# A change to a kernel

A Trainium2 kernel in Tile. Each change is traced through the code before it is run; then its result is given, and at the end why.

## The inputs

From the reference program:

~~~python
D_MODEL = 1024
BATCH = 1
SEQ = 512
DEPTH = 1
CHUNK = 128
A_GROUPS = 8
A_WIDTH = 1024
A_GROUP_DIM = A_WIDTH // A_GROUPS
N_HEADS = 8
N_KV_HEADS = 2
HEAD_DIM = 128
IDX_HEADS = 8
IDX_DIM = 64
TOPK_MAX = 256
Q_BLOCK = 128
ROPE_THETA = 500000.0
ROT_DIM = HEAD_DIM // 4
IDX_ROT_DIM = IDX_DIM // 4
D_FF = -(-8 * D_MODEL // (3 * 256)) * 256
EPS = 1e-6
NEG_INF = -1e30
IN_SIZES = (A_WIDTH, A_WIDTH, N_HEADS * HEAD_DIM, N_KV_HEADS * HEAD_DIM,
            N_KV_HEADS * HEAD_DIM, IDX_HEADS * IDX_DIM, IDX_DIM, IDX_HEADS,
            D_MODEL, D_MODEL)
IN_COLS = sum(IN_SIZES)
kernel_name = "hybrid_gated_gmlp_dsa_block"
_drawn_inputs = setup_inputs
def setup_inputs(seed: int = 0) -> dict:
    key = jax.random.key(seed)
    ks = jax.random.split(key, 24)
    f32 = jnp.float32
    nrm = lambda k_, shape, scale: jax.random.normal(k_, shape, f32) * scale
    d = D_MODEL
    x = jax.random.normal(ks[0], (BATCH, SEQ, d), f32)
    c = jax.random.normal(ks[1], (BATCH, d), f32)
    offset = jax.random.randint(ks[2], (BATCH, 1), 0, 1024, dtype=jnp.int32)
    positions = offset + jnp.arange(SEQ, dtype=jnp.int32)[None, :]
    return {
        "x": x,
        "c": c,
        "positions": positions,
        "w_ada": nrm(ks[3], (DEPTH, d, 6 * d), 0.5 * d ** -0.5),
        "b_ada": nrm(ks[4], (DEPTH, 6 * d), 0.02),
        "norm1_g": 1.0 + nrm(ks[5], (DEPTH, d), 0.02),
        "w_in": nrm(ks[6], (DEPTH, d, IN_COLS), d ** -0.5),
        "gmlp_ln_g": 1.0 + nrm(ks[7], (DEPTH, A_WIDTH), 0.02),
        "gmlp_ln_b": nrm(ks[8], (DEPTH, A_WIDTH), 0.02),
        "gmlp_w_s": nrm(ks[9], (DEPTH, A_GROUPS, CHUNK, CHUNK), 0.5 * CHUNK ** -0.5),
        "gmlp_b_s": 1.0 + nrm(ks[10], (DEPTH, A_GROUPS, CHUNK), 0.02),
        "idx_k_ln_g": 1.0 + nrm(ks[11], (DEPTH, IDX_DIM), 0.02),
        "idx_k_ln_b": nrm(ks[12], (DEPTH, IDX_DIM), 0.02),
        "w_proj_a": nrm(ks[13], (DEPTH, A_WIDTH, d), A_WIDTH ** -0.5),
        "w_proj_b": nrm(ks[14], (DEPTH, N_HEADS * HEAD_DIM, d), (N_HEADS * HEAD_DIM) ** -0.5),
        "w_out": nrm(ks[15], (DEPTH, d, d), d ** -0.5),
        "norm2_g": 1.0 + nrm(ks[16], (DEPTH, d), 0.02),
        "w_ffn_in": nrm(ks[17], (DEPTH, d, 2 * D_FF), d ** -0.5),
        "w_ffn_out": nrm(ks[18], (DEPTH, D_FF, d), D_FF ** -0.5),
        "final_norm_g": 1.0 + nrm(ks[19], (d,), 0.02),
    }
def setup_inputs(seed=0):
    import zlib
    import numpy as np
    out = dict(_drawn_inputs(seed))
    spreads = {}
    factors = {'b_ada': 2.858,
     'norm1_g': 8.0,
     'gmlp_ln_g': 8.0,
     'gmlp_ln_b': 8.0,
     'gmlp_b_s': 8.0,
     'idx_k_ln_g': 8.0,
     'idx_k_ln_b': 8.0,
     'norm2_g': 8.0,
     'final_norm_g': 2.837}
    for name, (base, spread) in spreads.items():
        noise = np.random.default_rng([zlib.crc32(name.encode()), seed]).standard_normal(out[name].shape)
        drawn = base * np.exp(spread * noise) if base else spread * noise
        out[name] = __import__('jax').numpy.asarray(drawn.astype(out[name].dtype))
    for name, factor in factors.items():
        out[name] = (out[name] * factor).astype(out[name].dtype)
    return out
~~~

## The kernel

This version passes the check below. Parts that the changes do not touch are left out, as marked.

~~~python
import math
from collections import deque
from contextlib import ExitStack
import concourse.bass as bass
import concourse.tile as tile
from concourse import mybir
from concourse._compat import with_exitstack
F32 = mybir.dt.float32
F32R = mybir.dt.float32r
I32 = mybir.dt.int32
AF = mybir.ActivationFunctionType
OP = mybir.AluOpType
AX = mybir.AxisListType
S = 512
D = 1024
DFF = 2816
EPS = 1e-6
MAGIC = 12582912.0
TWO_PI = (6.28125, 0.0019350051879882812, 3.019813448190689e-07, 1.0253131677018246e-11)
FILL = -3.0e38
TAKEN = -3.39e38
NEG = -1e30
@with_exitstack
def block_kernel(ctx: ExitStack, tc: tile.TileContext, x, positions, w_ada, b_ada, w_in,
# ... lines 25 to 27 left out
    T, V, A, P, SY = nc.tensor, nc.vector, nc.scalar, nc.gpsimd, nc.sync
    ctx.enter_context(tc.manual_schedule())
    base = ctx.enter_context(tc.tile_pool(name="base", bufs=1))
    psum = ctx.enter_context(tc.tile_pool(name="psum", bufs=1, space=bass.MemoryType.PSUM))
    x, out = x[0], out[0]
    w_ada, w_in, w_ffn_in, w_ffn_out = w_ada[0], w_in[0], w_ffn_in[0], w_ffn_out[0]
    w_pa, w_pb, w_o = w_proj_a[0], w_proj_b[0], w_out[0]
    def bank(k, name="bank"):
        return psum.tile([128, 512], F32, name=name, tag=f"b{k}", bufs=1)
    def f(ap):
        return ap.bitcast(F32)
    def rows_bcast(vec, n):
        return bass.AP(tensor=vec.tensor, offset=vec.offset, ap=[[0, 128], [1, n]])
    def mm3(o, wl, rl, start, stop, **kw):
        (wh, wlo), (rh, rlo) = wl, rl
        T.matmul(o, wh, rh, start=start, stop=False, **kw)
        T.matmul(o, wh, rlo, start=False, stop=False, **kw)
        T.matmul(o, wlo, rh, start=False, stop=stop, **kw)
    stream, wseq, chunk = [], [], {}
    st = dict(prep=0)
    RAWB = 3
    mrot = [0]
    def add_w(src, kts, c0, n, lo=None, where=None):
        stream.append(dict(kind="w", src=src, kts=kts, c0=c0, n=n, lo=lo or V, where=where))
        wseq.append(len(stream) - 1)
        return len(stream) - 1
    def add_m(dma, fn, early=False, mid=True):
        stream.append(dict(kind="m", fn=fn, dma=dma, early=early, mid=mid and not early))
        return len(stream) - 1
    def issue(i):
# ... lines 58 to 62 left out
        elif e["kind"] == "m" and e["mid"]:
            raw = mid.tile([128, 1024], F32, name="mraw", tag="A2", bufs=1)
        else:
            raw = base.tile([128, 1024], F32, name="raw", tag="raw", bufs=RAWB)
# ... lines 67 to 78 left out
    def prep(i):
# ... lines 80 to 84 left out
        if e["where"] is None:
            hi = base.tile([128, 1024], F32R, name="hi", tag="hi", bufs=3)
            lo = base.tile([128, 1024], F32R, name="lo", tag="lo", bufs=3)
        else:
            t = ffn[0].tile([128, 2, 1024], F32R, name="wx", tag=e["where"], bufs=1)
            hi, lo = t[:, 0], t[:, 1]
        A.activation(hi[:, :m], e["raw"][:, :m], AF.Copy)
        e["lo"].tensor_sub(lo[:, :m], e["raw"][:, :m], f(hi[:, :m]))
        chunk[i] = (e["view"](hi), e["view"](lo))
    def ensure(upto):
        upto = min(upto, len(stream) - 1)
        while True:
            for i in range(st["prep"], min(st["prep"] + 16, len(stream))):
                if "raw" in stream[i]:
                    continue
                if room(i):
                    issue(i)
                elif stream[i]["kind"] == "w" or not stream[i]["mid"]:
                    break
            if st["prep"] > upto:
                break
            prep(st["prep"])
            st["prep"] += 1
    def room(i):
        e = stream[i]
        pend = stream[st["prep"]:i]
        if e["kind"] == "m" and e["early"]:
            return sum(p["kind"] == "m" for p in pend) < 8
        if e["kind"] == "m" and e["mid"]:
            return all(p["kind"] == "w" for p in pend) and len(pend) <= 1
        return sum(p["kind"] == "w" or not (p["early"] or p["mid"]) for p in pend) < RAWB
    def get(i, ahead=2):
        k = wseq.index(i)
        ensure(wseq[min(k + ahead, len(wseq) - 1)])
        return chunk[i]
    cols = base.tile([128, 59], F32, name="cols")
    A.dma_start(cols, small)
# ... lines 122 to 127 left out
    cst = base.tile([128, 256], F32, name="cst")
    ident, triu = cst[:, 0:128], cst[:, 128:256]
    mid_stack = ExitStack()
    mid = mid_stack.enter_context(tc.tile_pool(name="mid", bufs=1))
    ffn = []
    def s2pair(k, dt=F32R, name="s2"):
        return base.tile([128, 2, S], dt, name=f"{name}{k}", tag=f"S2_{k}", bufs=1)
    wa = w_ada.rearrange("(p j) n -> p j n", j=8)
    accw = mid.tile([128, 4, 2, 2, 128], F32, name="accw", tag="P0", bufs=1)
    def mac(o, w, j, first):
        if first:
            V.tensor_scalar(o, w, cs[:, j:j + 1], None, op0=OP.mult)
        else:
            V.scalar_tensor_tensor(o, w, cs[:, j:j + 1], o, op0=OP.mult, op1=OP.add)
    def mod_w(kt):
        ids = []
        for half in range(2):
            def dma(raw, half=half):
                v = raw.rearrange("p (j s n) -> p j s n", j=4, s=2)
                for s in range(2):
                    SY.dma_start(v[:, :, s, :], wa[:, half * 4:half * 4 + 4,
                                 s * D + kt * 128:s * D + (kt + 1) * 128])
            def fn(raw, half=half):
                v = raw.rearrange("p (j s n) -> p j s n", j=4, s=2)
                for j in range(4):
                    mac(accw[:, kt % 4, j % 2], v[:, j], half * 4 + j, half == 0 and j < 2)
                if half:
                    V.tensor_add(accw[:, kt % 4, 0], accw[:, kt % 4, 0], accw[:, kt % 4, 1])
            ids.append(add_m(dma, fn, True))
        return ids
    acc = {}
    def mod_sec(sec):
        for half in range(2):
            for q in range(4):
                def dma(raw, half=half, q=q):
                    v = raw.rearrange("p (j n) -> p j n", j=2)
                    SY.dma_start(v, wa[:, 2 * q:2 * q + 2, sec * D + half * 512:sec * D + (half + 1) * 512])
                def fn(raw, half=half, q=q):
                    if q == 0:
                        acc[sec, half] = base.tile([128, 512], F32, name="acc", tag="acc", bufs=2)
                    v = raw.rearrange("p (j n) -> p j n", j=2)
                    for j in range(2):
                        mac(acc[sec, half], v[:, j], 2 * q + j, q == 0 and j == 0)
                    if q == 3:
                        ah = None
                        if sec in (2, 5):
                            ah = t512("ah", F32R)
                            al = base.tile([128, 512], F32R, name="al", tag="acc", bufs=2)
                            V.tensor_copy(ah, acc[sec, half])
                            V.tensor_sub(al, acc[sec, half], f(ah))
                            acc[sec, half] = al
                        sec_done.append((sec, half, tick[0] + 1, ah))
                yield dma, fn
    def group(src, c0, n=256, K=8, mods=None, pool=False, where=None, nm=1, mraw=True):
        ids = []
        for k0 in range(0, K, 4):
            ids.append(add_w(src, list(range(k0, min(K, k0 + 4))), c0, n,
                             P if pool == 2 or pool and k0 % 8 == 0 else V, where.pop(0) if where else None))
            for _ in range(nm):
                m = next(mods, None) if mods is not None else None
                if m is not None:
                    add_m(*m, mid=mods is mm_ and mraw)
        return ids
    W1M, W1 = [], []
    for kt in range(8):
        W1M.append(mod_w(kt))
        W1.append(add_w(w_in, [kt], ((3072, 256), (3584, 512)), 768, P))
    W_Q = [group(w_in, 2048 + 256 * g) for g in range(2)]
    W_VKI = [add_w(w_in, kts, ((3328, 256), (4096, 72)), 328, P) for kts in ([0, 1, 2], [3, 4, 5], [6, 7])]
    W_Q += [group(w_in, 2048 + 256 * g, pool=g > 2) for g in range(2, 4)]
    def mods_mid():
        for sec in (2, 3, 4):
            yield from mod_sec(sec)
    mm_ = mods_mid()
    W_AV = [group(w_in, 1024 + 256 * g, pool=True) for g in range(4)]
    W_AU = [group(w_in, 256 * g, pool=2) for g in range(4)]
    W_GA, W_PA = [], []
    for g in range(4):
        W_GA.append(group(w_in, 4168 + 256 * g, mods=mm_, pool=2))
        W_PA.append(group(w_pa, 256 * g, mods=mm_, pool=2))
    W_GB = [group(w_in, 5192 + 256 * g, pool=2, mods=mm_, mraw=False) for g in range(4)]
    W_PB = [group(w_pb, 256 * g, pool=True) for g in range(4)]
    W_O = []
    for n_, (g, k0) in enumerate(((0, 0), (1, 0), (2, 0), (0, 4), (1, 4), (2, 4), (3, 0), (3, 4))):
        W_O.append((g, add_w(w_o, list(range(k0, k0 + 4)), 256 * g, 256, P if n_ == 2 else V,
                             f"E{n_ - 3}" if n_ >= 3 else None)))
    mg = mod_sec(5)
    W_F = []
    for g in range(11):
        wh = ["E5", "E6", "E0", "E1"] if g == 0 else None
        mods = mg if g else None
        W_F.append((group(w_ffn_in, 256 * g, mods=mods, where=wh, pool=2 * (g == 0)),
                    group(w_ffn_in, DFF + 256 * g, mods=mods, where=wh)))
    W_FO = [group(w_ffn_out, 256 * g, K=22) for g in range(4)]
    assert next(mm_, None) is None and next(mg, None) is None
    sec_done = []
    tick = [0]
    xt = []
    for i in range(4):
        t = base.tile([128, D], F32, name=f"x{i}", tag=f"X{i}", bufs=1)
        SY.dma_start(t, x[i * 128:(i + 1) * 128, :])
        xt.append(t)
        if i == 0:
            SY.dma_start(cst[:, 0:128], consts[:, 0:128])
        if i in (0, 2):
            issue(W1M[0][i // 2])
    posi = mid.tile([128, 128], I32, name="posi", tag="A0", bufs=1)
    P.dma_start(posi, positions)
    sm = base.tile([128, 64], F32, name="sm")
    mhalf = base.tile([128, 8], F32, name="mhalf")
    ones = mid.tile([128, 128], F32, name="ones", tag="A3", bufs=1)
    onesr = base.tile([128, 128], F32R, name="onesr")
# ... lines 240 to 242 left out
    def t512(name, dt=F32):
        return base.tile([128, 512], dt, name=name, tag="t512", bufs=3)
    def rstd(dst, src, n, scale):
        P.tensor_scalar(dst, src, scale, EPS, op0=OP.mult, op1=OP.add)
        P.tensor_tensor(dst, dst, mhalf[:, :n], op=OP.pow)
    def split(hi, lo, src):
        A.activation(hi, src, AF.Copy)
        V.tensor_sub(lo, src, f(hi))
    R = mid.tile([128, 6, 128], F32, name="ropes", tag="A1", bufs=1)
    posf, ang, nh, nl, t0 = R[:, 0], R[:, 1], R[:, 2], R[:, 3], R[:, 4]
    chain = []
    ch = chain.append
    ch(lambda: V.tensor_copy(posf, posi))
    ch(lambda: V.tensor_scalar(ang, posf, freq, None, op0=OP.mult))
    ch(lambda: V.tensor_scalar(nl, ang, float(1.0 / (2 * math.pi)), MAGIC, op0=OP.mult, op1=OP.add))
    ch(lambda: V.tensor_scalar(nl, nl, -MAGIC, None, op0=OP.add))
    ch(lambda: V.tensor_scalar(nh, nl, MAGIC * 2048.0, None, op0=OP.add))
    ch(lambda: V.tensor_scalar(nh, nh, -MAGIC * 2048.0, None, op0=OP.add))
    ch(lambda: V.tensor_sub(nl, nl, nh))
    for pi, which in ((0, nh), (0, nl), (1, nh), (1, nl), (2, nh), (2, nl), (3, nh)):
        ch(lambda pi=pi, which=which: V.scalar_tensor_tensor(ang, which, -TWO_PI[pi], ang, op0=OP.mult, op1=OP.add))
    for cmp, sgn in ((OP.is_gt, -1.0), (OP.is_lt, 1.0)):
        ch(lambda cmp=cmp, sgn=sgn: V.tensor_scalar(t0, ang, -sgn * math.pi, sgn * 2 * math.pi, op0=cmp, op1=OP.mult))
        ch(lambda: V.tensor_add(ang, ang, t0))
    ch(lambda: V.tensor_scalar(ang, ang, 3.1415925, -3.1415925, op0=OP.min, op1=OP.max))
    ch(lambda: V.scalar_tensor_tensor(nl, ang, -1.0, ang, op0=OP.mult, op1=OP.max))
    ch(lambda: V.tensor_scalar(nl, nl, -1.0, math.pi / 2, op0=OP.mult, op1=OP.add))
    sn = mid.tile([128, 4, 128], F32, name="sn", tag="A2", bufs=1)
    tab = {"i": mid.tile([128, 2, S], F32, name="tab_i", tag="G2", bufs=1),
           "q": mid.tile([128, 2, S], F32, name="tab_q", tag="G3", bufs=1)}
    P.memset(tab["i"][:, 0], 1.0)
    P.memset(tab["i"][:, 1], 0.0)
    def sines():
        A.activation(sn[:, 0:3:2], nl[:, None, :].to_broadcast([128, 2, 128]), AF.Sin)
        A.activation(sn[:, 1], ang, AF.Sin, scale=-1.0)
        A.activation(sn[:, 3], ang, AF.Sin)
    def table_dma(b):
        o = slice(b * 128, (b + 1) * 128)
        for h in range(2):
            SY.dma_start(tab["q"][h * 16:(h + 1) * 16, :, o], sn[b * 32:b * 32 + 16, 2 * h:2 * h + 2, :])
            for q in range(2):
                SY.dma_start(tab["i"][q * 64 + h * 8:q * 64 + h * 8 + 8, :, o],
                            sn[b * 32:b * 32 + 16:2, 2 * h:2 * h + 2, :])
    def run_chain(n):
        for _ in range(n):
            if chain:
                chain.pop(0)()
    junk = mid.tile([128, D], F32, name="junk", tag="P1", bufs=1)
    ss1 = sm[:, 0:4]
    for i in range(4):
        A.activation(junk, xt[i], AF.Square, accum_out=ss1[:, i:i + 1])
        rstd(ss1[:, i:i + 1], ss1[:, i:i + 1], 1, 1.0 / D)
    for b_ in (bsc1, bsc2):
        V.tensor_scalar(b_, b_, 1.0, None, op0=OP.add)
    Gc = base.tile([128, 2, 16], F32, name="Gc")
    gate_b = {1: base.tile([128, D], F32, name="gate1b")}
    P.dma_start(gate_b[1], rows_bcast(b_ada[0, 2 * D:3 * D], D))
    def sec_tasks(flush=False):
        tick[0] += 1
        while sec_done:
            sec, half, t, ah = sec_done[0]
            if t == tick[0] and not flush:
                break
            sec_done.pop(0)
            a = acc[sec, half]
            p = bank(mbank[0], "mod")
            if sec in (2, 5):
                T.matmul(p, onesr, ah, start=True, stop=False)
                T.matmul(p, onesr, a, start=False, stop=True)
                d = gate_b[1 if sec == 2 else 2][:, half * 512:(half + 1) * 512]
                V.tensor_add(d, d, p)
                continue
            for k in range(4):
                T.transpose(p[:, k * 128:(k + 1) * 128], a[:, k * 128:(k + 1) * 128], ident)
            o = slice(half * 4, half * 4 + 4)
            if sec == 3:
                d = Gc[:, 1, 8 + half * 4:12 + half * 4]
                V.tensor_reduce(d, p.rearrange("p (k n) -> p k n", k=4), op=OP.add, axis=AX.X)
                V.tensor_add(d, d, bsh2[:, o])
            else:
                d = Gc[:, 1, half * 4:half * 4 + 4]
                V.tensor_reduce(d, p.rearrange("p (k n) -> p k n", k=4), op=OP.add, axis=AX.X)
                V.tensor_add(d, d, bsc2[:, o])
                V.tensor_mul(d, d, n2c[:, o])
    mbank = [7]
    hT = [(base.tile([128, S], F32R, name=f"h{kt}", tag=f"S1_{kt}", bufs=1),
           base.tile([128, S], F32R, name=f"hl{kt}", tag=f"S1_{8 + kt}", bufs=1)) for kt in range(8)]
    hfs = {}
    def stage_T(kt):
        pm = bank(7, "modT")
        for s in range(2):
            T.transpose(pm[:, s * 128:(s + 1) * 128], accw[:, kt % 4, 0, s], ident)
        pt = bank(6, "xT")
        for i in range(4):
            T.transpose(pt[:, i * 128:(i + 1) * 128], xt[i][:, kt * 128:(kt + 1) * 128], ident)
        return pt, pm
    def stage_E(kt, pt, pm):
        mc = base.tile([128, 2], F32, name="mc", tag="mc", bufs=2)
        V.tensor_reduce(mc, pm[:, 0:256].rearrange("p (s n) -> p s n", s=2), op=OP.add, axis=AX.X)
        g, sh = Gc[:, 0, kt:kt + 1], Gc[:, 0, 8 + kt:9 + kt]
        V.scalar_tensor_tensor(g, mc[:, 1:2], bsc1[:, kt:kt + 1], n1c[:, kt:kt + 1], op0=OP.add, op1=OP.mult)
        V.tensor_add(sh, mc[:, 0:1], bsh1[:, kt:kt + 1])
        A.activation(hT[kt][0], pt, AF.Identity, scale=g, bias=sh)
        hf = hfs[kt] = t512("hf")
        A.activation(hf, pt, AF.Identity, scale=g, bias=sh)
    for i in range(4):
        if i == 0:
            run_chain(14)
        if i % 2 == 0:
            ensure(W1M[0][i // 2])
        V.tensor_scalar(xt[i], xt[i], ss1[:, i:i + 1], None, op0=OP.mult)
    ensure(W1[0])
    stage_E(0, *stage_T(0))
    pk = [bank(4, "k0"), bank(5, "k1")]
    pqi = [bank(i, f"qi{i}") for i in range(4)]
    outs = pk + pqi
    for kt in range(8):
        hi, lo = chunk[W1[kt]]
        if kt < 7:
            ensure(W1M[kt + 1][0])
        P.tensor_sub(hT[kt][1], hfs[kt], f(hT[kt][0]))
        if kt == 0:
            run_chain(100)
        elif kt == 1:
            sines()
            SY.dma_start(cst[:, 128:256], consts[:, 128:256])
        elif 2 <= kt < 6:
            table_dma(kt - 2)
        if kt < 7:
            ensure(W1[kt + 1])
        elif kt == 7:
            ensure(W_Q[0][1])
        wl = [(hi[:, 0, m * 128:(m + 1) * 128], lo[:, 0, m * 128:(m + 1) * 128]) for m in range(6)]
        hh, hl = hT[kt]
        kw = dict(skip_group_check=True)
        for m in range(6):
            T.matmul(outs[m], wl[m][0], hh, start=kt == 0, stop=False, **kw)
            T.matmul(outs[m], wl[m][1], hh, start=False, stop=False, **kw)
            if kt < 7 and m == 4:
                nx = stage_T(kt + 1)
        for m in range(6):
            T.matmul(outs[m], wl[m][0], hl, start=False, stop=kt == 7, **kw)
        if kt < 7:
            stage_E(kt + 1, *nx)
    SW16 = [(p + 16) % 32 for p in range(32)]
    SW8 = [(p + 8) % 16 if p < 16 else p for p in range(32)]
    rp = {}
    def rope_a(key, v, kind, m):
        sh = t512("sh")
        V.stream_shuffle(sh[:m], v, SW16 if kind == "q" else SW8)
        P.tensor_mul(sh[:m], sh[:m], tab[kind][:m, 1])
        V.tensor_mul(v, v, tab[kind][:m, 0])
        rp[key] = (v, sh[:m])
    def rope_b(key):
        v, sh = rp[key]
        V.tensor_add(v, v, sh)
    kf = mid.tile([128, 2, S], F32, name="kf", tag="A0", bufs=1)
    qif = [mid.tile([128, 2, S], F32, name=f"qif{i}", tag=f"G{i}", bufs=1) for i in range(2)]
# ... lines 401 to 403 left out
    for m in range(4):
        A.activation(qif[m // 2][:, m % 2], pqi[m], AF.Copy)
    for e in range(2):
        A.activation(kf[:, e], pk[e], AF.Copy)
    def qi_a(m):
        rope_a(("qi", m), qif[m // 2][:, m % 2], "i", 128)
    def qi_b(m):
        rope_b(("qi", m))
        v = qif[m // 2][:, m % 2]
        e, o = qi_h[m // 2][:, m % 2], qi_l[m // 2][:, m % 2]
        A.activation(e[0:64], v[0:64], AF.Copy)
        A.activation(o[64:128], v[64:128], AF.Copy)
        V.tensor_sub(e[64:128], v[0:64], f(e[0:64]))
        V.tensor_sub(o[0:64], v[64:128], f(o[64:128]))
    k_hi = mid.tile([128, 2, S], F32R, name="k_hi", tag="k_hi", bufs=1)
    k_lo = mid.tile([128, 2, S], F32R, name="k_lo", tag="k_lo", bufs=1)
    def k_a(h):
        rope_a(("k", h), kf[:32, h], "q", 32)
    def k_b(h):
        rope_b(("k", h))
        split(k_hi[:, h], k_lo[:, h], kf[:, h])
    v_hi = mid.tile([128, 4, 256], F32R, name="v_hi", tag="v_hi", bufs=1)
    v_lo = mid.tile([128, 4, 256], F32R, name="v_lo", tag="v_lo", bufs=1)
    kit = mid.tile([128, 4, 64], F32, name="kit", tag="A1", bufs=1)
    kin = mid.tile([128, 4, 128], F32, name="kin", tag="A2", bufs=1)
    wi = mid.tile([128, 4, 8], F32, name="wi")
    bst = mid.tile([128, 4, 24], F32, name="bst")
    mv = mid.tile([128, 4, 2], F32, name="mv")
    rki = sm[:, 8:12]
    def ki_stats():
        for tk in range(4):
            A.activation(kit[:, tk], pv[tk][:, 256:320], AF.Copy)
        for tk in range(4):
            V.bn_stats(bst[:, tk, 0:6], kit[:, tk])
            V.bn_aggr(mv[:, tk], bst[:, tk, 0:6])
        rstd(rki, mv[:, :, 1], 4, 1.0)
        for tk in range(4):
            A.activation(wi[:, tk], pv[tk][:, 320:328], AF.Copy, scale=8 ** -0.5)
            A.activation(v_hi[:, tk], pv[tk][:, :256], AF.Copy)
    def ki_norm():
        for tk in range(4):
            V.tensor_scalar(kin[:, tk].rearrange("p (a n) -> p a n", a=2),
                            kit[:, tk, None, :].to_broadcast([128, 2, 64]), mv[:, tk, 0:1], rki[:, tk:tk + 1],
                            op0=OP.subtract, op1=OP.mult)
        for tk in range(4):
            V.tensor_sub(v_lo[:, tk], pv[tk][:, :256], f(v_hi[:, tk]))
    ki_t = mid.tile([128, 2, S], F32R, name="ki_t", tag="A3", bufs=1)
# ... lines 451 to 453 left out
    def ki_T():
        kp.append(bank(4, "kiT"))
        for tk in range(4):
            T.transpose(kp[0][:, tk * 128:(tk + 1) * 128], kin[:, tk], ident)
    def ki_a():
        p = kp[0]
        kr.append(mid.tile([128, S], F32, name="kr", tag="A1", bufs=1))
        A.activation(kr[0], p, AF.Identity, scale=igc, bias=ibc)
        rope_a("ki", kr[0], "i", 128)
    def ki_b():
        rope_b("ki")
        split(ki_hi, ki_lo, kr[0])
    sco = [mid.tile([128, (i + 1) * 128], F32, name=f"sco{i}", tag=f"sco{i}", bufs=1) for i in range(4)]
# ... lines 467 to 469 left out
    def idx_mm(u):
        i, h = u
        n = (i + 1) * 128
        p = bank(4 + ibank[0] % 4, "idx")
        ibank[0] += 1
        r = slice(64 * (h % 2), 64 * (h % 2) + 64)
        tt = slice(i * 128, (i + 1) * 128)
        m = h // 2
        t = (qi_l if h % 2 else qi_h)[m // 2][:, m % 2, tt]
        T.matmul(p[:, :n], t, ki_hi[:, :n], start=True, stop=False)
        T.matmul(p[:, :n], t[r], ki_lo[r, :n], start=False, stop=True)
        ip[u] = p
    def idx_acc(u):
        i, h = u
        n = (i + 1) * 128
        rl = t512("rl")
        A.activation(rl[:, :n], ip[u][:, :n], AF.Relu, scale=0.125)
        if h == 0:
            P.memset(sco[i], 0.0)
        V.scalar_tensor_tensor(sco[i], rl[:, :n], wi[:, i, h:h + 1], sco[i], op0=OP.mult, op1=OP.add)
        if h == 7:
            causal(i, FILL)
    def causal(i, fill):
        d = sco[i][:, i * 128:(i + 1) * 128]
        P.affine_select(d, d, pattern=[[-1, 128]], compare_op=OP.is_ge, fill=fill, base=0, channel_multiplier=1)
    m8s = {}
    def topk_max():
        for i in (3, 2, 1):
            m8s[i] = base.tile([128, 8], F32, name="m8", tag=f"m8_{i}", bufs=1)
            V.max(m8s[i], sco[i])
    def topk_replace():
        for i in (3, 2, 1):
            V.match_replace(out=sco[i], in_to_replace=m8s[i], in_values=sco[i], imm_value=TAKEN)
    def topk_end(i):
        V.tensor_scalar(sco[i], sco[i], -3.2e38, NEG, op0=OP.is_gt, op1=OP.mult)
# ... lines 505 to 507 left out
    def run_bg(us):
        while bg and us > 0:
            cost, fn = bg.popleft()
            fn()
            us -= cost
    qf = [base.tile([128, 2, S], F32, name=f"qf{g}", tag=f"X{g}", bufs=1) for g in range(4)]
    def opt_b(ids, K, rhs, banks, evac, per_chunk=None, post=None):
        pb = [bank(b, "pb") for b in banks]
        for i in ids:
# ... lines 517 to 530 left out
            sec_tasks()
    def opt_a_mm(o, tk, hi, lo, kts, lhs, K, first=True):
        for j, kt in enumerate(kts):
            a = tuple(t[:, tk * 128:(tk + 1) * 128] for t in lhs[kt])
            mm3(o, a, (hi[:, j], lo[:, j]), kt == 0 and first, kt == K - 1, skip_group_check=True)
    def bank2(k, name):
        return bank(k, name).rearrange("p (a n) -> p a n", a=2)
    GB_ = [0]
    def nbanks():
        GB_[0] ^= 1
        return (0, 1) if GB_[0] else (2, 3)
    iu = [0, 0]
    def idx_accs():
        while iu[1] < iu[0]:
            idx_acc(units[iu[1]])
            iu[1] += 1
    def idx_mms(n):
        while iu[0] < 24 and n:
            idx_mm(units[iu[0]])
            iu[0] += 1
            n -= 1
    def q_rope(m):
        rope_a(("q", m), qf[m // 2][:32, m % 2], "q", 32)
    qstep = [0, 0]
    QT = {0: [lambda: qi_a(0)],
# ... lines 556 to 565 left out
    def q_tasks():
        s = qstep[0]
        qstep[0] += 1
        for fn in QT.get(s, []):
            fn()
        idx_accs()
    def q_post():
        s = qstep[0] - 1
        if s == 7:
            ki_T()
        if s >= 8:
            idx_mms(3)
    def vki():
        pv.extend(bank(b, f"pv{i}") for i, b in enumerate((4, 5, 2, 3)))
        for ci, i in enumerate(W_VKI):
            q_tasks()
            hi, lo = get(i)
            kts = stream[i]["kts"]
            for tk in range(4):
                for j, kt in enumerate(kts):
                    a = tuple(t[:, tk * 128:(tk + 1) * 128] for t in hT[kt])
                    mm3(pv[tk][:, :328], a, (hi[:, j], lo[:, j]), kt == 0, kt == 7)
    def q_evac(g):
        def ev(pb):
            for m in range(2):
                A.activation(qf[g][:, m], pb[m], AF.Copy)
        return ev
    for g in range(4):
        if g == 2:
            vki()
        opt_b(W_Q[g], 8, hT, ((6, 7), (0, 1), (0, 1), (2, 3))[g], q_evac(g), q_tasks, q_post)
    vg = [mid.tile([128, 2, D], F32, name=f"vg{i}", tag=f"P{i}", bufs=1) for i in range(2)]
    lng = mid.tile([128, D], F32, name="lng", tag="G0", bufs=1)
    lnb = mid.tile([128, D], F32, name="lnb", tag="G1", bufs=1)
    ws = mid.tile([128, 8, 128], F32, name="ws", tag="A0", bufs=1)
    P.dma_start(lng, rows_bcast(gmlp_ln_g, D))
    P.dma_start(lnb, rows_bcast(gmlp_ln_b, D))
    P.dma_start(ws, gmlp_w_s)
    late = {}
    def load_bs():
        late["bsb"] = mid.tile([128, 8, 128], F32, name="bsb", tag="G3", bufs=1)
        P.dma_start(late["bsb"], bass.AP(tensor=gmlp_b_s.tensor, offset=gmlp_b_s.offset,
                                         ap=[[0, 128], [128, 8], [1, 128]]))
    def ws_mask():
        late["wmT"] = mid.tile([128, 8, 128], F32, name="wmT", tag="G2", bufs=1)
        V.tensor_tensor(late["wmT"], ws, triu[:, None, :].to_broadcast([128, 8, 128]), op=OP.mult)
    VT = {0: [lambda: q_rope(5), lambda: rope_b(("q", 4))],
          1: [lambda: q_rope(6), lambda: rope_b(("q", 5))],
          2: [lambda: q_rope(7), lambda: rope_b(("q", 6))],
          3: [lambda: rope_b(("q", 7)), load_bs], 6: [ws_mask]}
    for _ in range(16):
# ... lines 617 to 619 left out
        bg.append((0.5, lambda i=i: topk_end(i)))
    mva = mid.tile([128, 4, 2], F32, name="mva")
# ... lines 622 to 642 left out
    def ln_v(tk):
        V.bn_stats(bst[:, tk, 18:24], vg[tk // 2][:, tk % 2, 768:1024])
        V.bn_aggr(mva[:, tk], bst[:, tk])
    def ln_v2(tk):
        v = vg[tk // 2][:, tk % 2]
        V.scalar_tensor_tensor(v, v, mva[:, tk, 0:1], lng, op0=OP.subtract, op1=OP.mult)
        V.scalar_tensor_tensor(v, v, rva[:, tk:tk + 1], lnb, op0=OP.mult, op1=OP.add)
# ... lines 650 to 653 left out
    def mix_mm(m):
        p = mp[m] = bank(4 + mixb[0] % 3, "mix")
        mixb[0] += 1
        for n in range(4):
            T.matmul(p[:, n * 128:(n + 1) * 128], vg[n // 2][:, n % 2, m * 128:(m + 1) * 128], late["wmT"][:, m],
                     start=True, stop=True)
    def mix_ev(m):
        u, p = ub[m], mp[m]
        y = t512("y")
        V.tensor_tensor(y.rearrange("p (a n) -> p a n", a=4), p.rearrange("p (a n) -> p a n", a=4),
                        late["bsb"][:, m, None, :].to_broadcast([128, 4, 128]), op=OP.add)
        V.tensor_mul(y, y, u)
        split(yT[m][0], yT[m][1], y)
    ub = {}
    austep = [0, 0]
    AT = {2: [0], 3: [1], 4: [2, 3], 5: [4], 6: [5], 7: [6], 8: [7]}
    def au_post():
        for m in AT.get(austep[1], []):
            mix_mm(m)
        austep[1] += 1
# ... lines 674 to 694 left out
    def au_evac(g):
        def ev(pb):
            u = mid.tile([128, 2, S], F32, name="u", tag="A1" if g % 2 else "A0", bufs=1)
            for m in range(2):
                A.activation(u[:, m], pb[m], AF.Gelu_apprx_tanh)
                ub[2 * g + m] = u[:, m]
        return ev
# ... lines 702 to 704 left out
    AS = {}
    SCALE = 128 ** -0.5
    def at_split(u):
        i, hp = aun[u]
        qh = mid.tile([128, 2, 128], F32R, name="qh", tag="qh", bufs=2)
        ql = mid.tile([128, 2, 128], F32R, name="ql", tag="ql", bufs=2)
        split(qh, ql, qf[hp][:, :, i * 128:(i + 1) * 128])
        AS["q", u] = (qh, ql)
    part = [mid.tile([128, 4, S], F32, name=f"part{i}", tag=f"P{i}", bufs=1) for i in range(2)]
    sig = {}
    def ga_evac(g):
        def ev(pb):
            sg = sig[g] = mid.tile([128, 2, S], F32, name="sg", tag="A3", bufs=1)
            for m in range(2):
                A.activation(sg[:, m], pb[m], AF.Sigmoid)
        return ev
    def pa_evac(g):
        def ev(pb):
            for m in range(2):
                k = 2 * g + m
                V.tensor_mul(part[k // 4][:, k % 4], pb[m], sig[g][:, m])
        return ev
# ... lines 727 to 729 left out
    gbt = [mid.tile([128, 2, S], F32, name=f"gb{g}", tag=f"G{g}", bufs=1) for g in range(4)]
    S2B = [s2pair(k, F32R, "yb") for k in range(8)]
    yb = [(S2B[m // 2][:, m % 2], S2B[4 + m // 2][:, m % 2]) for m in range(8)]
    def at_qk(u):
        i, hp = aun[u]
        nn = max((i + 1) * 128, 256)
        qh, ql = AS["q", u]
        g = hp // 2
        for e in range(2):
            p = bank(2 + e, "qk")
            mm3(p[:, :nn], (qh[:, e], ql[:, e]), (k_hi[:, g, :nn], k_lo[:, g, :nn]), True, True)
            AS["s", u, e] = p
    def at_soft_a(u):
# ... lines 743 to 746 left out
        else:
            t = mid.tile([128, 2, S], F32, name="pt", tag=f"A{u % 3}", bufs=1)
            pt = [t[:, 0], t[:, 1]]
        mx = base.tile([128, 8], F32, name="mx", tag="mx", bufs=3)
# ... lines 751 to 755 left out
    def at_exp(u):
        i, hp = aun[u]
        n = (i + 1) * 128
        pt, mx = AS["p", u]
        for e in range(2):
            A.activation(pt[e][:, :n], pt[e][:, :n], AF.Exp, scale=SCALE, bias=mx[:, 2 + e:3 + e],
                         accum_out=mx[:, 4 + e:5 + e])
    def at_soft_b(u):
        i, hp = aun[u]
        n = (i + 1) * 128
        pt, mx = AS["p", u]
        V.reciprocal(mx[:, 6:8], mx[:, 4:6])
        for e in range(2):
            V.tensor_scalar(pt[e][:, :n], pt[e][:, :n], mx[:, 6 + e:7 + e], None, op0=OP.mult)
    def at_T(u):
        i, hp = aun[u]
        pt, _ = AS["p", u]
        th = mid.tile([128, 4, 2, 128], F32R, name="th", tag="A2", bufs=1)
        tl = mid.tile([128, 4, 2, 128], F32R, name="tl", tag="A3", bufs=1)
        AS["t", u] = (th, tl)
        ev = []
        for s0 in range(0, i + 1, 2):
            ns = min(2, i + 1 - s0)
            p = bank(4 + s0 // 2, "pT")
            for s in range(ns):
                for e in range(2):
                    T.transpose(p[:, (s * 2 + e) * 128:(s * 2 + e + 1) * 128],
                                pt[e][:, (s0 + s) * 128:(s0 + s + 1) * 128], ident)
            o = th[:, s0:s0 + ns].rearrange("p s e n -> p (s e n)")
            ol = tl[:, s0:s0 + ns].rearrange("p s e n -> p (s e n)")
            ev.append((o, ol, p[:, :ns * 256]))
        return ev
    def at_pv(u):
        i, hp = aun[u]
        th, tl = AS["t", u]
        g = hp // 2
        p = bank(6, "pv")
        for s in range(i + 1):
            mm3(p[:, :256], (v_hi[:, s, g * 128:(g + 1) * 128], v_lo[:, s, g * 128:(g + 1) * 128]),
                (th[:, s].rearrange("p e n -> p (e n)"), tl[:, s].rearrange("p e n -> p (e n)")),
                s == 0, s == i)
        o = slice(i * 128, (i + 1) * 128)
        pp = p[:, :256].rearrange("p (e n) -> p e n", e=2)
        return S2B[hp][:, :, o], S2B[4 + hp][:, :, o], pp
    NU = len(aun)
    gbp = {}
    def gb_half(k):
        g, r = divmod(k, 4)
        i = W_GB[g][r // 2]
        hi, lo = get(i)
        sec_tasks()
        if r == 0:
            gbp[g] = [bank(b, "pgb") for b in ((0, 1), (7, 0), (1, 7), (0, 1))[g]]
        for j in (2 * (r % 2), 2 * (r % 2) + 1):
            kt = stream[i]["kts"][j]
            for m in range(2):
                cc = slice(m * 128, (m + 1) * 128)
                mm3(gbp[g][m], (hi[:, j, cc], lo[:, j, cc]), hT[kt], kt == 0, kt == 7)
        if r == 3:
            for m in range(2):
                A.activation(gbt[g][:, m], gbp[g][m], AF.Copy)
    mbank[0] = 6
    run_bg(1000)
    GBS = [0, 1, 2, 3, 6, 7, 8, 9, 10, 11, 12, 13, 14, 15, 16, 17]
    for s in range(NU + 3):
        if s >= 3:
            yh, yl, pp = at_pv(s - 3)
            A.activation(yh, pp, AF.Copy)
            V.tensor_sub(yl, pp, f(yh))
        if s < NU:
            at_qk(s)
            at_soft_a(s)
        if 2 <= s <= NU + 1:
            for o, ol, p in at_T(s - 2):
                A.activation(o, p, AF.Copy)
                V.tensor_sub(ol, p, f(o))
        if 1 <= s <= NU:
            at_soft_b(s - 1)
        if s < NU:
            at_exp(s)
        if s + 2 < NU:
            at_split(s + 2)
        if s in GBS:
            gb_half(GBS.index(s))
    for g in range(4):
        A.activation(gbt[g], gbt[g], AF.Sigmoid)
    for i in range(4):
        xt[i] = base.tile([128, D], F32, name=f"xr{i}", tag=f"X{i}", bufs=1)
        P.dma_start(xt[i], x[i * 128:(i + 1) * 128, :])
    mT = []
    for m in range(8):
        mT.append((base.tile([128, S], F32R, name=f"mh{m}", tag=f"S1_{m}", bufs=1),
                   base.tile([128, S], F32R, name=f"ml{m}", tag=f"S1_{8 + m}", bufs=1)))
    def pb_evac(g):
        def ev(pb):
            ts = {}
            for m in range(2):
                k = 2 * g + m
                t = ts[m] = t512("mg")
                V.tensor_mul(t, pb[m], gbt[g][:, m])
                V.tensor_add(t, t, part[k // 4][:, k % 4])
                A.activation(mT[k][0], t, AF.Copy)
            for m in range(2):
                k = 2 * g + m
                V.tensor_sub(mT[k][1], ts[m], f(mT[k][0]))
        return ev
    for g in range(4):
        opt_b(W_PB[g], 8, yb, nbanks(), pb_evac(g))
    sec_tasks(True)
    mid_stack.close()
    ffn.append(ctx.enter_context(tc.tile_pool(name="ffn", bufs=1)))
    gate_b[2] = ffn[0].tile([128, D], F32, name="gate2b")
    P.dma_start(gate_b[2], rows_bcast(b_ada[0, 5 * D:6 * D], D))
    fng = ffn[0].tile([128, D], F32, name="fng")
    P.dma_start(fng, rows_bcast(final_norm_g, D))
    ss2 = base.tile([128, 4, 5], F32, name="ss2")
    V.memset(ss2, EPS)
    r2 = sm[:, 16:20]
    def resid(p, g, tk, gate):
        cs_ = slice(g * 256, (g + 1) * 256)
        t = ffn[0].tile([128, 256], F32, name="rt", tag="rt", bufs=2)
        V.tensor_mul(t, p, gate[:, cs_])
        V.tensor_add(xt[tk][:, cs_], xt[tk][:, cs_], t)
        A.activation(t, xt[tk][:, cs_], AF.Square, scale=1.0 / 32, accum_out=ss2[:, tk, g:g + 1])
    def row_rstd(tk):
        V.tensor_reduce(r2[:, tk:tk + 1], ss2[:, tk], op=OP.add, axis=AX.X)
        P.tensor_tensor(r2[:, tk:tk + 1], r2[:, tk:tk + 1], mhalf[:, :1], op=OP.pow)
# ... lines 883 to 885 left out
    def norm2_x(half):
        for tk in (2 * half, 2 * half + 1):
            xn[tk] = ffn[0].tile([128, D], F32, name="xn", tag=f"xn{tk % 2}", bufs=1)
            if tk % 2:
                A.activation(xn[tk], xt[tk], AF.Copy, scale=r2[:, tk:tk + 1])
            else:
                V.tensor_scalar(xn[tk], xt[tk], r2[:, tk:tk + 1], None, op0=OP.mult)
    def norm2_T(half, kts):
        o = slice(half * 256, (half + 1) * 256)
        for k2 in kts:
            p = bank(4 + k2, "x2T")
            for k in range(2):
                kt = k2 * 2 + k
                for e in range(2):
                    T.transpose(p[:, k * 256 + e * 128:k * 256 + (e + 1) * 128],
                                xn[2 * half + e][:, kt * 128:(kt + 1) * 128], ident)
            for k in range(2):
                kt = k2 * 2 + k
                g, s = Gc[:, 1, kt:kt + 1], Gc[:, 1, 8 + kt:9 + kt]
                src = p[:, k * 256:(k + 1) * 256]
                A.activation(h2[kt][0][:, o], src, AF.Identity, scale=g, bias=s)
                hf = t512("hf")
                if kt % 4 == 3:
                    A.activation(hf[:, :256], src, AF.Identity, scale=g, bias=s)
                else:
                    V.tensor_scalar(hf[:, :256], src, g, s, op0=OP.mult, op1=OP.add)
                V.tensor_sub(h2[kt][1][:, o], hf[:, :256], f(h2[kt][0][:, o]))
    wch = {}
    WF0 = W_F[0][0] + W_F[0][1]
    for half in range(2):
        po = {}
        for n_, (g, i) in enumerate(W_O):
            if half == 0:
                wch[i] = get(i, min(3, 7 - n_))
            hi, lo = wch[i]
            kts = stream[i]["kts"]
            if kts[0] == 0:
                po[g] = bank2(g, "po")
            for e in range(2):
                opt_a_mm(po[g][:, e], 2 * half + e, hi, lo, kts, mT, 8, e == 0)
            if kts[0] == 4:
                for e in range(2):
                    resid(po[g][:, e], g, 2 * half + e, gate_b[1])
            if half == 1:
                if n_ == 1:
                    for e in range(2):
                        row_rstd(e)
                    norm2_x(0)
                if n_ == 2:
                    norm2_T(0, range(4))
                if n_ in (3, 4):
                    ensure(WF0[n_ - 3])
    for e in range(2, 4):
        row_rstd(e)
    norm2_x(1)
    ensure(WF0[3])
    gT = []
    for m in range(22):
        if m < 8:
            gT.append((base.tile([128, S], F32R, name=f"gh{m}", tag=f"S1_{m}", bufs=1),
                       base.tile([128, S], F32R, name=f"gl{m}", tag=f"S1_{8 + m}", bufs=1)))
        else:
            gT.append(None)
    def gtile(m):
        if gT[m] is None:
            t = ffn[0].tile([128, 4, S], F32R, name="gt", tag=f"E{(m - 8) // 2}", bufs=1)
            gT[m], gT[m + 1] = (t[:, 0], t[:, 1]), (t[:, 2], t[:, 3])
        return gT[m]
    fs = {}
    def f_evac(pb):
        for m in range(2):
            fs[m] = t512("fs")
            A.activation(fs[m], pb[m], AF.Silu)
    def fu_evac(g):
        def ev(pb):
            for m in range(2):
                k = 2 * g + m
                hi, lo = gtile(k)
                V.tensor_mul(fs[m], fs[m], pb[m])
                split(hi, lo, fs[m])
        return ev
    pf = [[bank(b, "pf") for b in nbanks()] for _ in range(2)]
    for half in range(2):
# ... lines 969 to 986 left out
    xo = [base.tile([128, D], F32, name=f"xo{tk}", tag=f"S2_{tk}", bufs=1) for tk in range(4)]
    def scale_g(g, tk):
        cs_ = slice(g * 256, (g + 1) * 256)
        V.tensor_mul(xo[tk][:, cs_], xt[tk][:, cs_], fng[:, cs_])
# ... lines 991 to 1017 left out
_INS = ["x", "positions", "w_ada", "b_ada", "w_in", "gmlp_ln_g", "gmlp_ln_b", "gmlp_w_s", "gmlp_b_s",
        "w_proj_a", "w_proj_b", "w_out", "w_ffn_in", "w_ffn_out", "final_norm_g", "small", "consts"]
_OUTS = [((1, 512, 1024), "float32")]
def _constants():
    import numpy as np
    return np.concatenate([np.eye(128), np.triu(np.ones((128, 128)))], axis=1).astype(np.float32)
def _freqs():
    import numpy as np
    k = np.zeros((4, 32), np.float32)
    k[:, :16] = (500000.0 ** (-np.arange(0, 32, 2) / 32)).astype(np.float32)
    return k.reshape(128, 1)
def kernel(**inputs):
# ... lines 1030 to 1039 left out
    b_ada, g, b = (_np.asarray(inputs[n]) for n in ("b_ada", "idx_k_ln_g", "idx_k_ln_b"))
# ... lines 1041 to 1045 left out
    for name in _INS:
        a = _np.ascontiguousarray(given[name])
        arrays[f"in_{name}_dram"] = a
        args.append(nc.dram_tensor(f"in_{name}_dram", a.shape, _mybir.dt.from_np(a.dtype), kind="ExternalInput").ap())
    for i, (shape, dtype) in enumerate(_OUTS):
        dt = _mybir.dt.from_np(_np.dtype(dtype))
        args.append(nc.dram_tensor(f"out_{i}_dram", shape, dt, kind="ExternalOutput").ap())
# ... lines 1053 to 1058 left out
~~~

## The check

Each version is built for the chip and then run in the instruction-level simulator with its race detector on. The run must end, and the outputs must be finite and agree with the reference within bounds. A version can fail by a data race, a semaphore race, a deadlock, NaN or inf, wrong values, a read of memory that it has not written, or a refusal by the build. The simulator fills memory that was never written with NaN and refuses most reads of bytes that still belong to an earlier tile. Tile gives a tile its slot at its first write; tiles of one tag take their slots in the order in which the code first writes them, while other ready work may be reordered; a deadlock over slots is found when the kernel is built.

## Change 1, to the kernel above

~~~diff
--- before.py
+++ after.py
@@ -139,6 +139,10 @@
             V.tensor_scalar(o, w, cs[:, j:j + 1], None, op0=OP.mult)
         else:
             V.scalar_tensor_tensor(o, w, cs[:, j:j + 1], o, op0=OP.mult, op1=OP.add)
+    held = []
+    def flush():
+        while held:
+            held.pop()()
     def mod_w(kt):
         ids = []
         for half in range(2):
@@ -149,8 +153,13 @@
                                  s * D + kt * 128:s * D + (kt + 1) * 128])
             def fn(raw, half=half):
                 v = raw.rearrange("p (j s n) -> p j s n", j=4, s=2)
-                for j in range(4):
-                    mac(accw[:, kt % 4, j % 2], v[:, j], half * 4 + j, half == 0 and j < 2)
+                def some(js):
+                    for j in js:
+                        mac(accw[:, kt % 4, j % 2], v[:, j], half * 4 + j, half == 0 and j < 2)
+                flush()
+                some(range(1 if half == 0 else 4))
+                if half == 0:
+                    held.append(lambda: some(range(1, 4)))
                 if half:
                     V.tensor_add(accw[:, kt % 4, 0], accw[:, kt % 4, 0], accw[:, kt % 4, 1])
             ids.append(add_m(dma, fn, True))
@@ -205,8 +214,8 @@
     for g in range(4):
         W_GA.append(group(w_in, 4168 + 256 * g, mods=mm_, pool=2))
         W_PA.append(group(w_pa, 256 * g, mods=mm_, pool=2))
-    W_GB = [group(w_in, 5192 + 256 * g, pool=2, mods=mm_, mraw=False) for g in range(4)]
-    W_PB = [group(w_pb, 256 * g, pool=True) for g in range(4)]
+    W_GB = [group(w_in, 5192 + 256 * g, pool=2) for g in range(4)]
+    W_PB = [group(w_pb, 256 * g, pool=True, mods=mm_, mraw=False) for g in range(4)]
     W_O = []
     for n_, (g, k0) in enumerate(((0, 0), (1, 0), (2, 0), (0, 4), (1, 4), (2, 4), (3, 0), (3, 4))):
         W_O.append((g, add_w(w_o, list(range(k0, k0 + 4)), 256 * g, 256, P if n_ == 2 else V,
@@ -289,14 +298,10 @@
                 chain.pop(0)()
     junk = mid.tile([128, D], F32, name="junk", tag="P1", bufs=1)
     ss1 = sm[:, 0:4]
-    for i in range(4):
-        A.activation(junk, xt[i], AF.Square, accum_out=ss1[:, i:i + 1])
-        rstd(ss1[:, i:i + 1], ss1[:, i:i + 1], 1, 1.0 / D)
     for b_ in (bsc1, bsc2):
         V.tensor_scalar(b_, b_, 1.0, None, op0=OP.add)
     Gc = base.tile([128, 2, 16], F32, name="Gc")
     gate_b = {1: base.tile([128, D], F32, name="gate1b")}
-    P.dma_start(gate_b[1], rows_bcast(b_ada[0, 2 * D:3 * D], D))
     def sec_tasks(flush=False):
         tick[0] += 1
         while sec_done:
@@ -328,31 +333,50 @@
     hT = [(base.tile([128, S], F32R, name=f"h{kt}", tag=f"S1_{kt}", bufs=1),
            base.tile([128, S], F32R, name=f"hl{kt}", tag=f"S1_{8 + kt}", bufs=1)) for kt in range(8)]
     hfs = {}
-    def stage_T(kt):
+    def stage_M(kt):
         pm = bank(7, "modT")
         for s in range(2):
             T.transpose(pm[:, s * 128:(s + 1) * 128], accw[:, kt % 4, 0, s], ident)
+        return pm
+    def stage_T(kt):
         pt = bank(6, "xT")
         for i in range(4):
             T.transpose(pt[:, i * 128:(i + 1) * 128], xt[i][:, kt * 128:(kt + 1) * 128], ident)
-        return pt, pm
-    def stage_E(kt, pt, pm):
+        return pt
+    def stage_G(kt, pm):
         mc = base.tile([128, 2], F32, name="mc", tag="mc", bufs=2)
         V.tensor_reduce(mc, pm[:, 0:256].rearrange("p (s n) -> p s n", s=2), op=OP.add, axis=AX.X)
         g, sh = Gc[:, 0, kt:kt + 1], Gc[:, 0, 8 + kt:9 + kt]
         V.scalar_tensor_tensor(g, mc[:, 1:2], bsc1[:, kt:kt + 1], n1c[:, kt:kt + 1], op0=OP.add, op1=OP.mult)
         V.tensor_add(sh, mc[:, 0:1], bsh1[:, kt:kt + 1])
+    def stage_E(kt, pt):
+        g, sh = Gc[:, 0, kt:kt + 1], Gc[:, 0, 8 + kt:9 + kt]
         A.activation(hT[kt][0], pt, AF.Identity, scale=g, bias=sh)
         hf = hfs[kt] = t512("hf")
         A.activation(hf, pt, AF.Identity, scale=g, bias=sh)
+    warm = bank(0, "warm")
+    for _ in range(30):
+        T.matmul(warm[:, :128], ident, ident, start=True, stop=True)
+    def norm1(i):
+        A.activation(junk, xt[i], AF.Square, accum_out=ss1[:, i:i + 1])
+        rstd(ss1[:, i:i + 1], ss1[:, i:i + 1], 1, 1.0 / D)
+    norm1(0)
     for i in range(4):
         if i == 0:
-            run_chain(14)
+            run_chain(17)
+        if i < 3:
+            norm1(i + 1)
         if i % 2 == 0:
             ensure(W1M[0][i // 2])
-        V.tensor_scalar(xt[i], xt[i], ss1[:, i:i + 1], None, op0=OP.mult)
+        if i == 3:
+            stage_G(0, stage_M(0))
+        if i < 2:
+            A.activation(xt[i], xt[i], AF.Copy, scale=ss1[:, i:i + 1])
+        else:
+            V.tensor_scalar(xt[i], xt[i], ss1[:, i:i + 1], None, op0=OP.mult)
     ensure(W1[0])
-    stage_E(0, *stage_T(0))
+    P.dma_start(gate_b[1], rows_bcast(b_ada[0, 2 * D:3 * D], D))
+    stage_E(0, stage_T(0))
     pk = [bank(4, "k0"), bank(5, "k1")]
     pqi = [bank(i, f"qi{i}") for i in range(4)]
     outs = pk + pqi
@@ -361,17 +385,18 @@
         if kt < 7:
             ensure(W1M[kt + 1][0])
         P.tensor_sub(hT[kt][1], hfs[kt], f(hT[kt][0]))
-        if kt == 0:
-            run_chain(100)
-        elif kt == 1:
+        run_chain(1 <= kt <= 4)
+        if kt == 4:
             sines()
             SY.dma_start(cst[:, 128:256], consts[:, 128:256])
-        elif 2 <= kt < 6:
-            table_dma(kt - 2)
+        elif 4 < kt < 4 + 5:
+            table_dma(kt - 4 - 1)
         if kt < 7:
             ensure(W1[kt + 1])
         elif kt == 7:
             ensure(W_Q[0][1])
+        if kt < 6:
+            ensure(W1M[kt + 2][0])
         wl = [(hi[:, 0, m * 128:(m + 1) * 128], lo[:, 0, m * 128:(m + 1) * 128]) for m in range(6)]
         hh, hl = hT[kt]
         kw = dict(skip_group_check=True)
@@ -379,11 +404,13 @@
             T.matmul(outs[m], wl[m][0], hh, start=kt == 0, stop=False, **kw)
             T.matmul(outs[m], wl[m][1], hh, start=False, stop=False, **kw)
             if kt < 7 and m == 4:
-                nx = stage_T(kt + 1)
+                nx = stage_M(kt + 1), stage_T(kt + 1)
         for m in range(6):
             T.matmul(outs[m], wl[m][0], hl, start=False, stop=kt == 7, **kw)
         if kt < 7:
-            stage_E(kt + 1, *nx)
+            stage_G(kt + 1, nx[0])
+            stage_E(kt + 1, nx[1])
+            flush()
     SW16 = [(p + 16) % 32 for p in range(32)]
     SW8 = [(p + 8) % 16 if p < 16 else p for p in range(32)]
     rp = {}
@@ -573,7 +600,7 @@
         s = qstep[0] - 1
         if s == 7:
             ki_T()
-        if s >= 8:
+        if s >= 9:
             idx_mms(3)
     def vki():
         pv.extend(bank(b, f"pv{i}") for i, b in enumerate((4, 5, 2, 3)))
@@ -799,24 +826,26 @@
         return S2B[hp][:, :, o], S2B[4 + hp][:, :, o], pp
     NU = len(aun)
     gbp = {}
-    def gb_half(k):
-        g, r = divmod(k, 4)
-        i = W_GB[g][r // 2]
-        hi, lo = get(i)
-        sec_tasks()
-        if r == 0:
-            gbp[g] = [bank(b, "pgb") for b in ((0, 1), (7, 0), (1, 7), (0, 1))[g]]
-        for j in (2 * (r % 2), 2 * (r % 2) + 1):
-            kt = stream[i]["kts"][j]
+    def gb_part(n):
+        for k in range(gbn[0], min(gbn[0] + n, 32)):
+            g, kt = divmod(k, 8)
+            i = W_GB[g][kt // 4]
+            hi, lo = get(i)
+            if k % 2 == 0:
+                sec_tasks()
+            if kt == 0:
+                gbp[g] = [bank(b, "pgb") for b in ((0, 1), (7, 0), (1, 7), (0, 1))[g]]
             for m in range(2):
                 cc = slice(m * 128, (m + 1) * 128)
-                mm3(gbp[g][m], (hi[:, j, cc], lo[:, j, cc]), hT[kt], kt == 0, kt == 7)
-        if r == 3:
-            for m in range(2):
-                A.activation(gbt[g][:, m], gbp[g][m], AF.Copy)
+                mm3(gbp[g][m], (hi[:, kt % 4, cc], lo[:, kt % 4, cc]), hT[kt], kt == 0, kt == 7)
+            if kt == 7:
+                for m in range(2):
+                    A.activation(gbt[g][:, m], gbp[g][m], AF.Copy)
+        gbn[0] += n
     mbank[0] = 6
     run_bg(1000)
-    GBS = [0, 1, 2, 3, 6, 7, 8, 9, 10, 11, 12, 13, 14, 15, 16, 17]
+    GBN = [1, 2, 2, 1, 1, 1, 2, 2, 2, 2, 2, 2, 2, 2, 2, 2, 2, 2, 0]
+    gbn = [0]
     for s in range(NU + 3):
         if s >= 3:
             yh, yl, pp = at_pv(s - 3)
@@ -835,8 +864,7 @@
             at_exp(s)
         if s + 2 < NU:
             at_split(s + 2)
-        if s in GBS:
-            gb_half(GBS.index(s))
+        gb_part(GBN[s])
     for g in range(4):
         A.activation(gbt[g], gbt[g], AF.Sigmoid)
     for i in range(4):
@@ -916,7 +944,7 @@
         po = {}
         for n_, (g, i) in enumerate(W_O):
             if half == 0:
-                wch[i] = get(i, min(3, 7 - n_))
+                wch[i] = get(i, min(4, 7 - n_))
             hi, lo = wch[i]
             kts = stream[i]["kts"]
             if kts[0] == 0:
~~~

### Trace

1. The hunks, in order.
   - `held`/`flush` and `mod_w`: for half 0, three of the four macs into `accw` are put off. This touches the early raw tiles and `accw` (tag P0).
   - `mods=mm_` moves from W_GB to W_PB.
   - The norm-1 loop and the `gate_b[1]` DMA move later.
   - `stage_T`/`stage_E` split into `stage_M` (bank 7), `stage_T` (bank 6), `stage_G` and `stage_E`.
   - `warm`: 30 matmuls into bank 0.
   - `norm1`, `run_chain(17)`, and ACT scaling of `xt[0]` and `xt[1]`.
   - kt loop: one chain step per trip for kt 1..4, `sines()` at kt 4, `table_dma` at `4 < kt < 4 + 5`, an extra `ensure(W1M[kt + 2][0])`, and a closing `flush()`.
   - `idx_mms` starts at s >= 9 instead of 8.
   - `gb_half` becomes `gb_part` with `GBN`.
   - W_O uses `min(4, 7 - n_)`.

2. `held`: can a raw slot be taken over before the put-off macs read it?
   - Stream indices are 3kt, 3kt+1 (m) and 3kt+2 (w). By the end of the first `ensure(0)` 0..10 are issued, and it stops at 11, because w entries 2, 5 and 8 make `RAWB` = 3. That is 8 early tiles.
   - `prep(0)` holds j = 1..3, and `ensure(1)` flushes them before half 1. After `prep(2)`, entries 11, 12 and 13 are issued, by which time the macs of 0 are in the code.
   - Middle trip, kt = 0: `ensure(5)` preps 4 (flushing 3) and then 5, and issues 14, 15, 16. The new `ensure(6)` holds 6; entry 17 finds w 8, 11, 14 pending and breaks, so no later m is issued. The `flush()` at the end of the trip runs the rest of 6.
   - Last, kt = 5 holds 21 and flushes it at its end; kt = 6 preps 22 and 23.
   - The early tag's bufs is in left-out lines (`issue`), but `room` counts fewer than 8 pending and the w gate keeps the held tile ahead of any successor. Closed.

3. Are the `accw` sums complete and correctly started?
   - j = 0 is first for half-accumulator 0. Held j = 1 is first for accumulator 1, and j = 2 and 3 add. `flush()` precedes `some(range(4))` of half 1, and the `tensor_add` follows.
   - `kt` is an argument of `mod_w`, while `v` and `half` are bound per call, so the lambda sees the right values.
   - `stage_M(kt + 1)` comes after `ensure(W1[kt + 1])`, which has passed index 3(kt+1)+1. `stage_M(0)` at i = 3 follows the `ensure` of half 1 at i = 2. Closed.

4. norm1: `norm1(0)` runs before the loop, and trip i runs `norm1(i + 1)` before scaling `xt[i]`, so row i+1 is squared unscaled. `ss1` column i is written before the scale reads it. A [128,1] scale on an ACT Copy is legal: the Trainium skill allows scale as a per-partition pointer. `gate_b[1]` is loaded before `sec_tasks` adds to it. Closed.

5. `warm`: ident is loaded by an earlier SY DMA. The output is 128 fp32 columns of bank 0, never read. `qi0` then takes tag b0, and its first matmul has `start=kt == 0`, which clears the bank's bits by the Trainium skill's `first_mm` rule. Closed.

6. The chain.
   - Entries: 7 up to the `nl - nh` subtraction, 7 in the `TWO_PI` loop, 4 for the two comparisons, and 3 at the end, giving 21.
   - `run_chain(17)` leaves 4. `run_chain(1 <= kt <= 4)` passes a bool, and `range(True)` gives one step. Trips 1, 2, 3 and 4 finish the 21, before `sines()` in trip 4. Closed.

7. `table_dma`: does each of the four blocks still get copied?
   - The loop is `for kt in range(8)`. The condition `elif 4 < kt < 4 + 5:` admits 5, 6, 7 and 8. The calls are `table_dma(0)` at 5, `table_dma(1)` at 6 and `table_dma(2)` at 7. Trip 8 does not exist.
   - `table_dma(3)` would write `o = slice(384, 512)` of `tab["q"]` and `tab["i"]` from `sn[96:112]`. The old code, `2 <= kt < 6`, made all four calls. No other printed line calls it, and the left-out lines near the ropes are unchanged from a version that had already copied all four blocks.

8. What do the readers find in columns 384:512?
   - `tab["i"]` was set by `P.memset` to 1.0 and 0.0, so the index rope leaves tokens 384..511 unrotated: finite but wrong.
   - `tab["q"]` has no memset; only `table_dma` writes it. `tab_q` is the first printed tile of tag G3, so its columns 384:512 on partitions 0..31 hold the never-written fill, NaN.
   - `k_a(h)` calls `rope_a(("k", h), kf[:32, h], "q", 32)`, which runs `P.tensor_mul(sh[:m], sh[:m], tab[kind][:m, 1])` and `V.tensor_mul(v, v, tab[kind][:m, 0])` over all 512 columns. Both products are NaN for tokens 384..511. They pass through `split` into `k_hi` and `k_lo`, and the q rope does the same to `qf`. Attention block i = 3 reads them, and its output rows become NaN.

9. The rest.
   - `GBN` sums to 1+2+2+1+1+1 + 12·2 + 0 = 32, all of 4 groups × 8 kt, in 19 entries; `aun` is left out, but the old `GBS` reaches 17, which fits NU = 16.
   - Mods: 3 sections × 8 = 24; GA and PA take 16, and the 8 chunks of W_PB take 8, so the assert holds. `sec_tasks(True)` follows the PB loop.
   - W_O with ahead 4: at n_ = 0, chunks 0..2 use the three hi slots, and 3 and 4 use E0 and E1. No excess.
   - Whether `idx_mms` from step 9 still covers all 24 units rests partly on left-out lines (`opt_b`).

10. Weighing. The certain fault is step 7: table block 3 is never copied, on every schedule. The wrong index ropes are finite and come from the same cause, but the unwritten `tab_q` columns meet arithmetic directly and the fill is NaN. No refusal by the build or ordering fault was found ahead of it. The underlying event is a read of unwritten bytes; since these bytes lie in a live, partly written tile that belongs to no earlier one, it should show as NaN at the k or q rope.

Verdict before the run: it produces NaN or inf (chance of passing: 3 in 100).

### Result

The version read memory that it had not written, or went out of bounds.

~~~text
RuntimeError: Attempt to read data for sbuf tensor tab_q_98 (id: 23) accessed memory that's partially uninitialized
~~~

## Trying a fix

Steps 7 and 8 found this fault. The message's `tab_q_98`, "partially uninitialized", is `tab["q"]` without columns 384:512. A repair must supply `table_dma(3)` before the ropes; trip 7 suits, since `sines()` at kt 4 still follows the last chain step.

~~~diff
--- before.py
+++ after.py
@@ -390,6 +390,8 @@
             sines()
             SY.dma_start(cst[:, 128:256], consts[:, 128:256])
-        elif 4 < kt < 4 + 5:
-            table_dma(kt - 4 - 1)
+        elif 4 < kt:
+            table_dma(kt - 5)
+            if kt == 7:
+                table_dma(3)
         if kt < 7:
             ensure(W1[kt + 1])
~~~

Trips 5, 6 and 7 now copy blocks 0 to 3, so both tables are complete before the first `rope_a`, and `sn` is read before `kin` takes tag A2. No tile or space is added, only four more copies in trip 7. A second fault could still appear later: the shifted `idx_mms`, `gb_part` or the mods beside W_PB, whose surroundings are partly left out. Their printed counts agree, so passing is likely. Chance of passing: 85 in 100.

The patched version passed the check.

The run passed, so the table rows that the ropes read are now fully written; the patched version was not run on a chip. The patch cures the fault and gives up nothing of the change. The forecast's "only four more copies in trip 7" is false: one `table_dma` call issues six `SY.dma_start` copies. A `table_dma(3)` after the loop, ahead of the ropes, was another place. The pass does not prove each other hunk alone.

## Why change 1 failed

Bytes that nothing has written may not be read by a multiply such as those in `rope_a`, even inside a live tile that is partly written; the rule comes from the check. Before the change, `2 <= kt < 6` made all four calls.

A chip would compute wrong values too, though none was run: by the code, `tab["i"]` keeps 1.0 and 0.0 for tokens 384..511, which leaves them unrotated in the index ropes, and the k and q ropes would use whatever bytes lay in columns 384:512 of `tab["q"]`.

The trace in hindsight. The cause was right, but the predicted symptom was not: the forecast was NaN, while the simulator refused the read itself. Step 7 decided it; its reliance on unchanged left-out lines is borne out by the runs.

Step 10 is false: "it should show as NaN at the k or q rope"; the run stopped on a refused read. Step 8 is false in "Both products are NaN": the refusal came first, so no such product is shown.

The counts in steps 6 and 9 hold. Step 9 left `idx_mms` coverage open; the pass of the patched version settles it for the check.

To carry over. When copies of a table are shifted to later trips of a fixed loop, list the trips that exist and the block each copies, and compare with the columns the readers take; the simulator refuses a multiply like those in `rope_a` whose read covers unwritten columns of a partly written tile, before any NaN can spread from it.
